# A change to a kernel

A Trainium2 kernel in raw Bass. Each change is traced through the code before it is run; then its result is given, and at the end why.

## The inputs

From the reference program:

~~~python
D_MODEL = 1024
BATCH = 1
SEQ = 256
DEPTH = 2
N_EVEN = (DEPTH + 1) // 2
N_ODD = DEPTH // 2
EPS = 1e-6
GLA_HEADS = 4
GLA_DK = 64
GLA_DV = 128
GLA_RANK = 16
GLA_TAU = 16.0
GLA_CHUNK = 64
GLA_QK = GLA_HEADS * GLA_DK
GLA_V = GLA_HEADS * GLA_DV
SWA_HEADS = 8
SWA_KV_HEADS = 2
SWA_HEAD_DIM = 64
SWA_GROUP = SWA_HEADS // SWA_KV_HEADS
WINDOW = 128
SWA_BLOCK = 128
SWA_Q = SWA_HEADS * SWA_HEAD_DIM
SWA_KV = SWA_KV_HEADS * SWA_HEAD_DIM
N_BUCKETS = 32
MAX_DISTANCE = 128
IN_SPLITS = (GLA_QK, GLA_QK, GLA_V, GLA_V, GLA_RANK, SWA_Q, SWA_KV, SWA_KV)
IN_COLS = GLA_QK + GLA_QK + GLA_V + GLA_V + GLA_RANK + SWA_Q + SWA_KV + SWA_KV
MIX_OUT = GLA_V + SWA_Q
POOL_WINDOWS = (2, 4, 8, 16)
POOL_GROUP = D_MODEL // 4
D_FF = 4 * D_MODEL
DEPTH_2 = 1
PLE_DIM = 256
MOBA_HEADS = 8
MOBA_HEAD_DIM = D_MODEL // 16
MOBA_WIDTH = MOBA_HEADS * MOBA_HEAD_DIM
MOBA_BLOCK = 256
MOBA_TOPK = 3
MOBA_Q_CHUNK = 64
RET_HEADS = 4
RET_HEAD_DIM = D_MODEL // 8
RET_CHUNK = 256
def setup_inputs(seed=0):
    out = dict(first_inputs(seed))
    for name, value in second_inputs(seed + 1).items():
        if name != "x":
            out[name + "_2"] = value
    return out
def setup_inputs(seed=0):
    import zlib
    import numpy as np
    out = dict(_drawn_inputs(seed))
    spreads = {}
    factors = {'gla_b_gate': 6.075,
     'gla_norm_w': 5.666,
     'attn_sinks': 8.0,
     'attn_norm_2': 3.161,
     'ret_norm_2': 7.448,
     'ffn_norm_2': 11.904,
     'conv_b_2': 31.371,
     'ple_norm_2': 200.0,
     'final_norm_2': 23.822,
     'p_2': 8.0,
     'w_ple_2': 8.0,
     'w_ple_gate_2': 8.0}
    for name, (base, spread) in spreads.items():
        noise = np.random.default_rng([zlib.crc32(name.encode()), seed]).standard_normal(out[name].shape)
        drawn = base * np.exp(spread * noise) if base else spread * noise
        out[name] = __import__('jax').numpy.asarray(drawn.astype(out[name].dtype))
    for name, factor in factors.items():
        out[name] = (out[name] * factor).astype(out[name].dtype)
    return out
~~~

## The kernel

This version passes the check below. Parts that the changes do not touch are left out, as marked.

~~~python
from contextlib import ExitStack
import concourse.bass as bass
from concourse import mybir
P = 128
F32 = mybir.dt.float32
F32R = mybir.dt.float32r
I32 = mybir.dt.int32
ALU = mybir.AluOpType
ACT = mybir.ActivationFunctionType
AX_X = mybir.AxisListType.X
S = 256
D = 1024
DT = D // P
COLS = 256
KT = 8
RAW = 4
FF = 4096
FF2 = 2816
F2T = FF2 // P
# ... lines 20 to 31 stand in the diff
HEADS = 8
NEG = -1e30
HANKEL = 384
POOL_PAD = 16
N_ATTN, N_OUT = 0, 9
# ... lines 37 to 43 left out
C_ID, C_ANTI, C_HOT, C_MASK, C_DIST, C_DECAY, C_CNT = 0, 128, 256, 384, 512, 768, 1792
C_ALL = C_CNT + 4 * POOL_PAD
V_NORM, V_ADAB, V_FINAL, V_ATTN2, V_FFN2, V_PLE2, V_FINAL2 = 0, 32, 128, 136, 144, 152, 160
V_RET, V_PSCALE, V_CONVB, V_GLAW, V_BGATE, V_CONVW, V_C = 168, 172, 180, 202, 203, 205, 271
# ... lines 48 to 53 left out
class Chain:
    def __init__(self, eng, sem):
        self.eng, self.sem, self.count, self.looped = eng, sem, 0, 0
    def __call__(self, ins):
        self.count += 1
        ins.then_inc(self.sem, 1)
        self.eng.wait_ge(self.sem, self.looped + self.count)
def build(nc, x, c, norm_w, ada_w, ada_b, attn_w_in, gla_w_gate, gla_b_gate, gla_norm_w, attn_sinks,
# ... lines 62 to 64 left out
    scratch = nc.dram_tensor("bias_rows", [HEADS, HANKEL], F32)
    def k_major(w):
        return w.rearrange("(t p) n -> p t n", p=P)
    w_in = k_major(attn_w_in[0])
# ... lines 69 to 78 left out
    ada = [k_major(ada_w[m // 2, m % 2]) for m in range(4)]
    ATTN_COLS = (2064, 1552, 0, 256, 1808, 512, 768, 1024, 1280)
    GLR_COL = 1536
    ctx = ExitStack()
    with ctx:
        def sb(name, shape, dt=F32, scope=ctx):
            return scope.enter_context(nc.sbuf_tensor(name, shape, dt))
        def sem(name):
            return ctx.enter_context(nc.semaphore(name))
# ... lines 88 to 96 left out
        X = sb("X", [P, DT, S])
        h_hi = sb("h_hi", [P, DT, S], F32R)
        h_lo = sb("h_lo", [P, DT, S], F32R)
        HN = [sb(f"HN{s}", [P, 2, S]) for s in range(2)]
# ... lines 101 to 103 left out
        rstd = sb("rstd", [P, S])
# ... lines 105 to 108 left out
        C = sb("C", [P, C_DECAY + 4 * POOL_PAD])
        V = sb("V", [P, V_ALL])
        c_silu = sb("c_silu", [P, DT])
        c_tmp = sb("c_tmp", [P, DT])
        MOD = sb("MOD", [P, 4, 3 * DT])
        GAIN = sb("GAIN", [P, 4, DT])
# ... lines 115 to 119 left out
        with ExitStack() as att:
            MIX = sb("MIX", [P, DT, S], F32, att)
            BIAS = sb("BIAS", [P, HEADS, S], F32, att)
            Q4 = sb("Q4", [P, 4, S], F32, att)
            K4 = sb("K4", [P, 4, S], F32, att)
            V4 = sb("V4", [P, 2, 512], F32, att)
            SS = sb("SS", [P, 2, 2, S], F32, att)
            PR = sb("PR", [P, 2, 2, S], F32, att)
            PT = sb("PT", [P, 2, 4, P], F32, att)
            stat = sb("stat", [P, 2, 8], F32, att)
            sinks = sb("sinks", [P, HEADS], F32, att)
            wide = sb("wide", [P, 8, 512], F32, att)
            GV = sb("GV", [P, 2, 512], F32, att)
            GG = sb("GG", [P, 4, S], F32, att)
            GE = sb("GE", [P, 4, S], F32, att)
            reset = sb("reset", [P, 2 * S], F32, att)
            ST = sb("ST", [P, HEADS_GLA, 3, P], F32, att)
            g_hi = sb("g_hi", [P, DT, 16], F32R, att)
            g_lo = sb("g_lo", [P, DT, 16], F32R, att)
            g_raw = sb("g_raw", [P, DT, 16], F32, att)
            w_gla = sb("w_gla", [16, S], F32, att)
            GL = sb("GL", [16, S], F32, att)
            rb = sb("rb", [32, HEADS], F32, att)
# ... lines 143 to 149 left out
        with ExitStack() as gated:
# ... lines 151 to 153 left out
            CV = sb("CV", [P, 2, S], F32, gated)
            GU = sb("GU", [P, 2, S], F32, gated)
            x_tok = sb("x_tok", [P, 2, D], F32, gated)
            orow = sb("orow", [P, 2, D], F32, gated)
            FIN2 = sb("FIN2", [P, D], F32, gated)
        relu = HN
        p_rows, p_hi, p_lo, ple = HN[0], e_hi[:, 0:2, :], e_lo[:, 0:2, :], e_rest
        SG = HN
# ... lines 162 to 168 stand in the diff
            wide[:, n, :].rearrange("p (t s) -> p t s", t=2) for n in range(8))
        RQ, RK, RG, RT = (
# ... lines 171 to 176 stand in the diff
        ident, anti = C[:, C_ID:C_ID + P], C[:, C_ANTI:C_ANTI + P]
        chunk_mask = C[:, C_MASK:C_MASK + P].bitcast(I32)
        C_CNT_AT = C_DECAY
        KET = wide[:, 3, :].rearrange("p (a s) -> p a s", a=4)
        AM = wide[:, 6:8, :].rearrange("p k (h s) -> p k h s", h=4)
        OSQ, RO = BIAS[:, 0:4, :], BIAS[:, 4:8, :]
# ... lines 183 to 192 left out
        def sems(*names):
            return [sem(n) for n in names]
        c_in, consts_in, vecs_in, x_in, small_in, glr_in, table_out, table_in, decay_in, p_in, out_done = sems(
            "c_in", "consts_in", "vecs_in", "x_in", "small_in", "glr_in", "table_out", "table_in", "decay_in",
# ... lines 197 to 203 stand in the diff
        a_free = sems(*(f"a_free{n}" for n in range(4)))
        down_half, down_free0, down_free1 = sems("down_half", "down_free0", "down_free1")
        dve_step, act_step, pe_step = sems("dve_step", "act_step", "pe_step")
        norm_ready, hhi_ready, h_ready, ssq_ready, rstd_ready, ms5_scaled = sems(
            "norm_ready", "hhi_ready", "h_ready", "ssq_ready", "rstd_ready", "ms5_scaled")
        e5_hi, e5_ready = sems("e5_hi", "e5_ready")
        pool_done = sem("pool_done")
        acc_clear, mod_ready, setup_ready, c_sigmoid = sems("acc_clear", "mod_ready", "setup_ready", "c_sigmoid")
        g_split, g_ready, max_ready, prob_ready, prob_scaled, mix_ready = sems(
            "g_split", "g_ready", "max_ready", "prob_ready", "prob_scaled", "mix_ready")
        z_ready, decay_ready, exp_ready, gla_ready, osq_ready, ors_ready = sems(
            "z_ready", "decay_ready", "exp_ready", "gla_ready", "osq_ready", "ors_ready")
        vt_ready, am_clear, st_first, gate_sigmoid = sems("vt_ready", "am_clear", "st_first", "gate_sigmoid")
        uhi_ready, u_ready, pool_normed, pool_shifted, pool_squared = sems(
            "uhi_ready", "u_ready", "pool_normed", "pool_shifted", "pool_squared")
        conv_ready, gelu_ready, fhi_ready, f_ready = sems("conv_ready", "gelu_ready", "fhi_ready", "f_ready")
        e6_hi, e6_ready, x_ready = sems("e6_hi", "e6_ready", "x_ready")
        phi_ready, ple_done, token_ms, token_rstd, rows_dve, rows_act = sems(
            "phi_ready", "ple_done", "token_ms", "token_rstd", "rows_dve", "rows_act")
        fin2_in, gate_half, row_ready, row_squared = sems("fin2_in", "gate_half", "row_ready", "row_squared")
# ... lines 224 to 231 left out
                take(f"turned{r}{v - 1}", 2)
            if v >= 2:
                take(f"att_out{r}{v - 2}", 3)
# ... lines 235 to 248 stand in the diff
        take_each(("sums1", 3), ("ms1", 2), ("gate1", 3),
                  ("scale2", 3), ("ms2", 2), ("shift2", 3), ("gate2", 0), ("sums3", 3), ("ms3", 2), ("gate3", 3),
                  ("ms4", 2), ("ms5", 3))
# ... lines 252 to 254 left out
        take_each(*((f"rs{h}", h % 2) for h in range(4)))
        take_each(("ro0", 2), ("ro1", 3), ("rm0", 0), ("rm1", 1), ("rv0", 2), ("rv1", 3), ("ms6", 2),
                  ("rows0", 2), ("rows1", 3), ("rows2", 2), ("ms7", 3), ("rows3", 2))
        def bank_empty(pe, name):
            bank, before = USE[name]
            if before:
                pe.wait_ge(a_free[bank], before)
            return A[bank]
        def bank_done(name, ins):
            ins.then_inc(a_full[USE[name][0]], 1)
        def bank_full(eng, name):
            bank, before = USE[name]
            eng.wait_ge(a_full[bank], before + 1)
            return A[bank]
        def bank_read(name, ins):
            ins.then_inc(a_free[USE[name][0]], 1)
# ... lines 271 to 277 stand in the diff
            return FDOWN_KT[(n - N_FDOWN) % 3] if N_FDOWN <= n < N_PLEG else KT
        block = ctx.enter_context(nc.Block())
        @block.sync
        def _(sp):
            def load(n, src, i=0):
                if n >= RAW:
                    sp.wait_ge(lo_done, n - RAW + 1 + i * 4)
                sp.dma_start(raw[n % RAW][:, 0:k_tiles(n), :], src).then_inc(raw_full[n % RAW], 16)
# ... lines 286 to 291 stand in the diff
                        (ada_b.rearrange("l s (t p) -> (l s t) p", p=P), 96, 0, 32)]
                at = 0
                for vec in (final_norm_w, attn_norm_2, ffn_norm_2, ple_norm_2, final_norm_2, ret_norm_2,
# ... lines 295 to 297 left out
                    rows.append((r, r.shape[0], 1, at))
                    at += r.shape[0]
# ... lines 300 to 320 stand in the diff
                for layer in range(2):
                    with sp.Fori(0, 4) as i:
                        for j in range(4):
                            load(N_UP[layer] + j, w_up1[layer][:, :, bass.ds(i * 4 * COLS + j * COLS, COLS)], i)
                    with sp.Fori(0, 4) as i:
                        for j in range(4):
                            load(N_DOWN[layer] + j,
                                 w_down1[layer][:, j * KT:(j + 1) * KT, bass.ds(i * COLS, COLS)], i)
                    if layer == 0:
                        load(N_POOL, w_pool)
                for j in range(14):
                    load(N_IN2 + j, w_in2[:, :, j * COLS:(j + 1) * COLS])
                    if j == 4:
                        sp.wait_ge(h_ready, 4 * SPLIT["n5"] + 1)
                        sp.dma_start(DECAY, shape_consts[:, C_DECAY:C_CNT].rearrange(
                            "p (h s) -> p h s", h=4)).then_inc(decay_in, 16)
                    if j == 5:
                        sp.wait_ge(h_ready, 4 * SPLIT["n5"] + 4)
                        sp.dma_start(p_rows[:, :, :], p_2[0, 0].rearrange("(k p) d -> p k d", p=P)
                                     ).then_inc(p_in, 16)
                sp.wait_ge(lo_done, N_PLE - RAW + 1)
                sp.dma_start(raw[N_PLE % RAW][:, :, :].rearrange("p (k g) n -> p k (g n)", k=2), w_ple
                             ).then_inc(raw_full[N_PLE % RAW], 16)
# ... lines 344 to 352 left out
                sp.wait_ge(e6_ready, 4)
# ... lines 354 to 359 left out
                for j in range(4):
                    load(N_PLEG + j, w_pleg[:, :, j * COLS:(j + 1) * COLS])
                for k, done in ((1, rows_dve), (0, rows_act)):
                    sp.wait_ge(done, 1)
                    sp.dma_start(out[0, k * P:(k + 1) * P, :], orow[:, k, :]).then_inc(out_done, 16)
                sp.wait_ge(out_done, 32)
        @block.gpsimd
        def _(pool):
# ... lines 368 to 386 stand in the diff
                pool.dma_start(ada_raw[ADA_SLOT[f]][:, :],
                               ada[m][:, bass.ds(i, 1), part * D:(part + 1) * D].rearrange(
                                   "p a n -> p (a n)")).then_inc(ada_full[ADA_SLOT[f]], 16)
            THIRDS = (((1, GATE), (2, SCALE), (2, SHIFT)), ((2, GATE), (3, SCALE), (3, SHIFT)))
            for q, (m, part) in enumerate(THIRDS[0]):
                pool.wait_ge(ada_used, ada_before(ADA_C + q))
                load(ADA_C + q, m, 0, part)
            bank_was_read(pool, "sums1")
            pool.memset(ada_acc[:, :, :], 0.0)
            pool.memset(late_acc[:, :, :], 0.0).then_inc(acc_clear, 1)
            with pool.Fori(1, DT) as i:
                for q, (m, part) in enumerate(THIRDS[0]):
                    pool.wait_ge(ada_used, i * 3 + (ADA_C + q - 2))
                    load_at(ADA_C + q, m, part, i)
            with pool.Fori(0, DT) as i:
                for q, (m, part) in enumerate(THIRDS[1]):
                    pool.wait_ge(ada_used, i * 3 + (ADA_D + q - 2))
                    load_at(ADA_D + q, m, part, i)
            bank_was_read(pool, "gate2")
            pool.memset(late_acc[:, GATE, :], 0.0).then_inc(acc_clear, 1)
            with pool.Fori(0, DT) as i:
                pool.wait_ge(ada_used, i + ADA_E)
                load_at(ADA_E, 3, GATE, i)
        @block.tensor
        def _(pe):
# ... lines 412 to 450 left out
            def early_block(n, u, ready, steps, norms=()):
# ... lines 452 to 454 left out
                for ks in (range(6), range(6, 8)):
                    for m in range(2):
                        cols = slice(m * P, m * P + P)
                        for k in ks:
# ... lines 459 to 462 left out
                            pe.matmul(o, wh, e_hi[:, k, :], start=m == 0 and k == 0, stop=False,
                                      skip_group_check=True)
                            pe.matmul(o, wh, e_lo[:, k, :], start=False, stop=False, skip_group_check=True)
                            last = pe.matmul(o, wl, e_hi[:, k, :], start=False, stop=k == 7,
                                             skip_group_check=True)
# ... lines 468 to 485 left out
            def mean_square(norm, squares=sq_sum):
                pe.wait_ge(ssq_ready, SQUARES[norm])
# ... lines 488 to 491 left out
            def add_sums(name, thirds, blocks):
                dst = bank_empty(pe, name)
                pe.wait_ge(ada_used, blocks)
                for n, (m, part) in enumerate(thirds):
                    for t in range(DT):
                        last = pe.matmul(dst[:, DT * n + t:DT * n + t + 1],
                                         sums_of(m, part)[:, part, t * P:(t + 1) * P],
                                         ones[:, 0:1], start=True, stop=True)
                bank_done(name, last)
# ... lines 501 to 539 left out
            bank_done("c", pe.transpose(bank_empty(pe, "c")[:, 0:DT], vrows[0:DT, 3, :], C[0:DT, C_ID:C_ID + DT]))
            def turn_x(q):
                dst = bank_empty(pe, f"x{q}")
                for t in range(2):
                    for k in range(2):
# ... lines 545 to 564 stand in the diff
                for m in range(2):
# ... lines 566 to 578 stand in the diff
            for t in range(DT):
                last = product(dst[0:16, 0:S], g_hi[:, t, :], g_lo[:, t, :], h_hi[:, t, :], h_lo[:, t, :],
                               t == 0, t == DT - 1)
            bank_done("glr", last)
            pe.wait_ge(vt_ready, 1)
            dst = bank_empty(pe, "vt")
            for k in range(2):
                last = pe.transpose(dst[:, k * P:k * P + P], VT[:, k * P:k * P + P], ident)
# ... lines 587 to 592 stand in the diff
                                 start=True, stop=True)
            bank_done("logits", last)
            pe.wait_ge(g_free[0], 1)
            pe.wait_ge(g_free[1], 1)
            scores(0, 0)
# ... lines 598 to 604 stand in the diff
            turned(0, 1)
            weighted(0, 0)
            second_half(3)
# ... lines 608 to 679 left out
            for m in range(2):
                bank_was_read(pe, f"go{m}")
                dst = bank_empty(pe, f"gm{m}")
                bank_done(f"gm{m}", pe.matmul(halves(dst), ones[:, :], OSQ[:, 2 * m:2 * m + 2, :],
                                              start=True, stop=True))
            second_half(8)
# ... lines 686 to 691 stand in the diff
            def up(layer):
                with pe.Fori(0, 4) as i:
                    for j in range(4):
# ... lines 695 to 735 left out
            add_sums("sums3", ((3, SHIFT), (3, SCALE)), ADA_E)
            dst = bank_empty(pe, "ms3")
            for g in range(4):
                pe.wait_ge(pool_squared, g + 1)
                for m in range(2):
                    last = pe.matmul(dst[:, 0:S], ones[:, :], pool_squares[g][:, m, :],
# ... lines 742 to 748 stand in the diff
                block_ready(N_IN2 + j)
                g_empty(U_IN2 + j)
                for m in range(2):
# ... lines 752 to 896 left out
        def _(dve):
            chain = Chain(dve, dve_step)
            ada_at = [0]
            def split_lo(n, i=0):
                k = k_tiles(n)
                dve.wait_ge(hi_done, n + 1 + i * 4)
                dve.tensor_tensor(w_lo[n % 2][:, 0:k, :], raw[n % RAW][:, 0:k, :],
                                  w_hi[n % 2][:, 0:k, :].bitcast(F32), ALU.subtract).then_inc(lo_done, 1)
            def ada_sum(f, m, k, part, i=0):
                if f in ADA_EARLY:
                    n = ADA_EARLY.index(f)
                    src = early[n]
                    dve.wait_ge(early_full[n], 16)
                else:
# ... lines 911 to 917 stand in the diff
                step = 2 if f >= ADA_E else 6
                dve.wait_ge(ada_used, f - since + 1 + i * step)
                dve.scalar_tensor_tensor(out=acc, in0=src, scalar=c_silu[:, bass.ds(i * 2 + k, 1)], in1=acc,
                                         op0=ALU.mult, op1=ALU.add).then_inc(ada_used, 1)
            def ada_next(count):
                for f in range(ada_at[0], ada_at[0] + count):
                    if f < ADA_B:
                        part, k = first_block(f)
                        ada_sum(f, 0, k, part)
                    else:
                        ada_sum(f, 1, (f - ADA_B) // 2, (SCALE, SHIFT)[f % 2])
                ada_at[0] += count
            THIRDS = (((1, GATE), (2, SCALE), (2, SHIFT)), ((2, GATE), (3, SCALE), (3, SHIFT)))
            def ada_pair(layer, n, i):
                m, part = THIRDS[layer][n % 3]
                ada_sum((ADA_C, ADA_D)[layer] + n, m, n // 3, part, i)
            def thirds(name, m, first, count):
                at = 3 * DT * m + DT * first
                src = bank_full(dve, name)
                bank_read(name, dve.tensor_tensor(
                    MOD[:, :, :].rearrange("p m n -> p (m n)")[:, at:at + DT * count], src[:, 0:DT * count],
                    V[:, V_ADAB + at:V_ADAB + at + DT * count], ALU.add))
                bank_was_read(dve, name)
            def factor(m):
                return dve.scalar_tensor_tensor(out=GAIN[:, m, :], in0=MOD[:, m, DT:2 * DT], scalar=1.0,
                                                in1=V[:, DT * m:DT * (m + 1)], op0=ALU.add, op1=ALU.mult)
            def modulation(m):
                thirds(f"sums{m}", m, SHIFT, 2)
                factor(m).then_inc(mod_ready, 1)
                dve.wait_ge(mod_ready, {1: 1, 3: 2}[m])
            ssq = [0]
            def add_squares(t, first):
# ... lines 950 to 956 left out
                dve.wait_ge(ssq_ready, ssq[0])
# ... lines 958 to 977 left out
            def residual_tile(phase, n, g, m, gate, i=0):
# ... lines 979 to 985 left out
                if gate is None:
                    part = HN[0][:, m, :]
                    dve.tensor_tensor(part, A[m][:, 0:S], rstd[:, :], ALU.mult).then_inc(free, 1)
# ... lines 989 to 1004 left out
            def low_pair(split, p, src, position=None, shift=None):
                position = p if position is None else position
                dve.wait_ge(hhi_ready, 4 * SPLIT[split] + position + 1)
                hi = h_hi[:, 2 * p:2 * p + 2, :].bitcast(F32)
                if shift is None:
                    ins = dve.tensor_tensor(h_lo[:, 2 * p:2 * p + 2, :], src, hi, ALU.subtract)
                else:
                    for m in range(2):
                        ins = dve.scalar_tensor_tensor(out=h_lo[:, 2 * p + m, :], in0=src[:, m, :],
                                                       scalar=shift[:, 2 * p + m:2 * p + m + 1],
                                                       in1=hi[:, m, :], op0=ALU.add, op1=ALU.subtract)
                ins.then_inc(h_ready, 1)
            def norm(split, k, gain, shift=None, roots=rstd, before_last=None):
                dve.wait_ge(rstd_ready, k + 1)
                for p in range(5):
                    if p < 4:
                        if p >= 2:
                            dve.wait_ge(h_ready, 4 * SPLIT[split] + p - 1)
                        if p == 3 and before_last:
                            before_last()
                        for m in range(2):
                            t = 2 * p + m
                            ins = dve.scalar_tensor_tensor(out=HN[p % 2][:, m, :], in0=X[:, t, :],
                                                           scalar=gain[:, t:t + 1], in1=roots[:, :],
                                                           op0=ALU.mult, op1=ALU.mult)
                        ins.then_inc(norm_ready, 1)
                    if p >= 1:
                        dve.wait_ge(norm_ready, 4 * NORMED[split] + p)
                        low_pair(split, p - 1, HN[(p - 1) % 2][:, :, :], shift=shift)
# ... lines 1034 to 1079 left out
            dve.memset(t8[:, :], NEG).then_inc(setup_ready, 1)
            dve.wait_ge(setup_ready, 1)
            chain(dve.memset(reset[:, :].rearrange("p (c j) -> p c j", j=64)[:, :, 0:1], 0.0))
            dve.wait_ge(c_sigmoid, 1)
            src = bank_full(dve, "c")
# ... lines 1085 to 1119 stand in the diff
                                           op1=ALU.subtract))
            chain(dve.tensor_scalar(GZ, GZ, 1.0 / 16.0, None, ALU.mult))
# ... lines 1122 to 1132 stand in the diff
            dve.wait_ge(g_free[3], 1)
            dve.tensor_tensor(GQ, GQ, EB, ALU.mult)
            dve.tensor_tensor(KE, GK, KE, ALU.mult)
            dve.tensor_tensor(GK, GK, ENB, ALU.mult).then_inc(gla_ready, 1)
            scaled(0, 3)
            ada_next(2)
            split_lo(6)
# ... lines 1140 to 1193 left out
            def gated_out(m):
                mix = MIX[:, 2 * m:2 * m + 2, :]
                dve.tensor_tensor(mix, mix, GG[:, 2 * m:2 * m + 2, :], ALU.mult).then_inc(mix_ready, 1)
                dve.wait_ge(mix_ready, m + 1)
            gate_of(0)
# ... lines 1199 to 1204 stand in the diff
                low_pair("mix0", m, MIX[:, 2 * m:2 * m + 2, :], position=2 + m)
            split_lo(10)
            for j in range(4):
                residual_pair(N_OUT + j, 9 + j, 2 * j, MOD[:, 0, 2 * DT:], squares=j < 3)
                if j < 3:
                    split_lo(N_OUT + j + 2)
                    ada_next(1)
# ... lines 1212 to 1269 left out
            dve.wait_ge(rstd_ready, 3)
# ... lines 1271 to 1281 left out
            for g in range(5):
                if g < 4:
# ... lines 1284 to 1300 left out
                    dve.tensor_tensor(hn[:, :, 0:POOL_PAD], head, H[:, tiles, POOL_PAD:2 * POOL_PAD],
                                      ALU.subtract).then_inc(norm_ready, 1)
                if g >= 1:
                    dve.wait_ge(norm_ready, 4 * NORMED["pool"] + g)
# ... lines 1305 to 1314 left out
            dve.wait_ge(rstd_ready, 5)
            bank_read("ms5", dve.tensor_tensor(ln_ms5[:, :], src[:, 0:S], rstd[:, :], ALU.mult))
            bank_was_read(dve, "ms5")
            dve.tensor_tensor(ln_ms5[:, :], ln_ms5[:, :], rstd[:, :], ALU.mult).then_inc(ms5_scaled, 1)
            dve.wait_ge(rstd_ready, 6)
# ... lines 1320 to 1437 left out
            for g in range(4):
# ... lines 1439 to 1446 left out
                dve.wait_ge(hhi_ready, 4 * SPLIT["n7"] + g + 1)
# ... lines 1448 to 1453 left out
            for j in range(4):
                cols = slice(j * COLS, (j + 1) * COLS)
                for k in range(2):
                    gate = SG[j % 2][:, k, :]
# ... lines 1458 to 1473 left out
        def _(act):
            chain = Chain(act, act_step)
            def split_hi(n, i=0):
                k = k_tiles(n)
                act.wait_ge(raw_full[n % RAW], 16 * (n // RAW + 1) + i * 16)
                if n >= 2:
                    act.wait_ge(block_used, n - 1 + i * 4)
                act.activation(w_hi[n % 2][:, 0:k, :], raw[n % RAW][:, 0:k, :], ACT.Copy
                               ).then_inc(hi_done, 1)
            def root(norm):
                src = bank_full(act, f"ms{norm}")
                bank_read(f"ms{norm}", act.activation(ln_ms[:, :], src[:, 0:S], ACT.Ln, bias=eps6[:, 0:1],
                                                      scale=1.0 / D))
                bank_was_read(act, f"ms{norm}")
                act.activation(rstd[:, :], ln_ms[:, :], ACT.Exp, scale=-0.5).then_inc(rstd_ready, 1)
            def high_norm(split, shift=None, before_last=None):
                for p in range(4):
                    if p == 3 and before_last is not None:
                        split_hi(before_last)
                    act.wait_ge(norm_ready, 4 * NORMED[split] + p + 1)
                    src = HN[p % 2]
                    if shift is None:
                        ins = act.activation(h_hi[:, 2 * p:2 * p + 2, :], src[:, :, :], ACT.Copy)
                    else:
                        for m in range(2):
                            t = 2 * p + m
                            ins = act.activation(h_hi[:, t, :], src[:, m, :], ACT.Identity,
                                                 bias=shift[:, t:t + 1])
                    ins.then_inc(hhi_ready, 1)
            def high_mix(p):
                act.activation(h_hi[:, 2 * p:2 * p + 2, :], MIX[:, 2 * p:2 * p + 2, :], ACT.Copy
                               ).then_inc(hhi_ready, 1)
            def leave(n, u, dst, scale=1.0):
                act.wait_ge(block_used, n + 1)
                act.activation(dst, halves(G[u % 4]), ACT.Copy, scale=scale).then_inc(g_free[u % 4], 1)
# ... lines 1509 to 1518 left out
            def probs(r, v):
                hp, keys = v // 2, S if v % 2 else P
                act.wait_ge(max_ready, ATT_UNITS * r + v + 1)
                for e in range(2):
# ... lines 1523 to 1526 left out
                    ins = act.activation(PR[:, v % 2, e, 0:keys], SS[:, v % 2, e, 0:keys], ACT.Exp,
                                         bias=nm, accum_out=stat[:, v % 2, 4 + e:5 + e])
# ... lines 1529 to 1538 left out
            def head_roots(names, eps, roots):
                for m, name in enumerate(names):
                    src = bank_full(act, name)
                    bank_read(name, act.activation(roots[m], halves(src), ACT.Ln, bias=eps[:, 0:1],
                                                   scale=1.0 / P))
                for m, name in enumerate(names):
                    bank_was_read(act, name)
                    act.activation(roots[m], roots[m], ACT.Exp, scale=-0.5).then_inc(ors_ready, 1)
            src = bank_full(act, "c")
            act.activation(c_tmp[:, :], src[:, 0:DT], ACT.Sigmoid).then_inc(c_sigmoid, 1)
            act.preload_act_table_set(ROOTS)
            for q in range(4):
# ... lines 1551 to 1565 stand in the diff
            act.activation(K4[:, 0, :], G[0][:, 0:S], ACT.Copy)
            act.activation(K4[64:128, 1, :], G[0][0:64, 0:S], ACT.Copy)
            act.activation(K4[0:64, 1, :], G[0][64:128, 0:S], ACT.Copy).then_inc(g_free[0], 1)
            split_hi(2)
            src = bank_full(act, "glr")
            bank_read("glr", act.activation(GL[:, :], src[0:16, 0:S], ACT.Copy))
            src = bank_full(act, "vt")
# ... lines 1573 to 1578 left out
            for m in range(2):
                act.activation(GZ[:, m, :], halves(src)[:, m, :], ACT.Identity,
                               bias=V[:, V_BGATE + m:V_BGATE + m + 1])
            for m in range(2):
                ins = act.activation(GA[:, m, :], halves(src)[:, m, :], ACT.Abs,
                                     bias=V[:, V_BGATE + m:V_BGATE + m + 1])
# ... lines 1585 to 1587 left out
            act.activation(GA, GA, ACT.Ln, bias=one[:, 0:1]).then_inc(z_ready, 1)
# ... lines 1589 to 1595 left out
            for m in range(2):
                for ch in range(4):
                    toks = slice(ch * 64, ch * 64 + 64)
                    ins = act.activation(KE[:, m, toks], GB[:, m, toks], ACT.Exp, scale=-1.0,
                                         bias=GB[:, m, ch * 64 + 63:ch * 64 + 64])
# ... lines 1601 to 1646 left out
            act.activation(GE[:, 0:2, :], GG[:, 0:2, :], ACT.Sigmoid).then_inc(gate_sigmoid, 1)
            prob_turned(0, 7)
            act.wait_ge(block_used, 9)
            act.activation(GE[:, 2:4, :], halves(G[0]), ACT.Sigmoid).then_inc(gate_sigmoid, 1)
# ... lines 1651 to 1665 left out
            act.activation(sq[:, :, :], X[:, 6:8, :], ACT.Square).then_inc(ssq_ready, 1)
# ... lines 1667 to 1670 left out
            def mlp(layer):
                start = chain.count
                with act.Fori(0, 4) as i:
                    chain.looped = i * 4
                    for j in range(4):
# ... lines 1676 to 1683 left out
                        act.activation(u_hi[:, bass.ds(i * 8 + 2 * j, 2), :], relu[j % 2][:, :, :],
                                       ACT.Copy).then_inc(uhi_ready, 1)
                chain.looped, chain.count = 0, start + 16
                with act.Fori(0, 4) as i:
                    for j in range(4):
                        if layer and j == 3:
                            for m in range(2):
                                act.wait_ge((down_free0, down_free1)[m], i + 7)
                                at = bass.ds(i * 2 + m, 1)
                                act.activation(e_hi[:, at, :].rearrange("p a s -> p (a s)"),
                                               X[:, at, :].rearrange("p a s -> p (a s)"), ACT.Identity,
                                               scale=gain5[:, at]).then_inc(e5_hi, 1)
# ... lines 1696 to 1699 left out
            for g in range(4):
                act.wait_ge(pool_normed, g + 1)
                for t in (2 * g, 2 * g + 1):
                    ins = act.activation(pad[0][:, t, POOL_PAD:], pad[0][:, t, POOL_PAD:], ACT.Identity,
                                         bias=MOD[:, 2, t:t + 1])
# ... lines 1705 to 1818 left out
            def gate(j, k):
# ... lines 1820 to 1826 left out
                act.activation(SG[j % 2][:, k, :], G[u % 4][:, 0:COLS], ACT.Sigmoid,
                               scale=t_rstd7[:, k:k + 1]).then_inc(g_free[u % 4], 1)
# ... lines 1829 to 1899 left out
~~~

## The check

Each version is built for the chip and then run in the instruction-level simulator with its race detector on. The run must end, and the outputs must be finite and agree with the reference within bounds. A version can fail by a data race, a semaphore race, a deadlock, NaN or inf, wrong values, a read of memory that it has not written, or a refusal by the build. The simulator fills memory that was never written with NaN and refuses most reads of bytes that still belong to an earlier tile.

## Change 1, to the kernel above

~~~diff
--- before.py
+++ after.py
@@ -20,12 +20,12 @@
 EPS = 1e-6
 GN_EPS = 1e-5
 def first_block(t):
-    return (1, 0, 2)[t // DT], t % DT
+    return (1, 2)[t // DT], t % DT
 SHIFT, SCALE, GATE = 0, 1, 2
-ADA_B, ADA_C, ADA_D, ADA_E = 24, 40, 64, 88
-ADA_EARLY = (3, 4, 5, 6, 7, 8, 19, 20)
-ADA_SLOT = [1 if f >= ADA_E else f % 3 for f in range(96)]
-ADA_LOADS = [sum(ADA_SLOT[e] == ADA_SLOT[f] and e not in ADA_EARLY for e in range(f + 1)) for f in range(96)]
+ADA_B, ADA_C, ADA_D, ADA_E, ADA_ALL = 16, 32, 56, 80, 88
+ADA_EARLY = (3, 4, 5, 6, 7, 11, 12)
+ADA_SLOT = [1 if f >= ADA_E else f % 3 for f in range(ADA_ALL)]
+ADA_LOADS = [sum(ADA_SLOT[e] == ADA_SLOT[f] and e not in ADA_EARLY for e in range(f + 1)) for f in range(ADA_ALL)]
 def ada_before(f):
     return max(e for e in range(f) if ADA_SLOT[e] == ADA_SLOT[f] and e not in ADA_EARLY) + 1
 HEADS_GLA = 4
@@ -162,7 +162,11 @@
         pool_squares = (sq_sum, sq, *HN)
         ln_ms5, rstd5 = sq[:, 0, :], sq[:, 1, :]
         early = [raw[1 + n // 2][:, 4 * (n % 2):4 * (n % 2) + 4, :].rearrange("p k n -> p (k n)")
-                 for n in range(6)] + [b[:, :, :].rearrange("p t s -> p (t s)") for b in (GE, GG)]
+                 for n in range(5)] + [b[:, :, :].rearrange("p t s -> p (t s)") for b in (GE, GG)]
+        shift_w = [b[:, :, :].rearrange("p t s -> p (t s)") for b in (Q4, K4, V4, GV)] + [
+            PT[:, :, :, :].rearrange("p a b s -> p (a b s)"),
+            wide[:, 4:6, :].rearrange("p a b -> p (a b)"), wide[:, 6:8, :].rearrange("p a b -> p (a b)"),
+            SS[:, :, :, :].rearrange("p a b s -> p (a b s)")]
         def sums_of(m, part):
             return late_acc if m == 3 or (m, part) == (2, GATE) else ada_acc
         GQ, GK, GZ, GA, GB, EB, ENB, KE = (
@@ -171,6 +175,7 @@
             wide[:, 2 * n:2 * n + 2, :].rearrange("p a b -> p (a b)").rearrange("p (t s) -> p t s", t=4)
             for n in range(4))
         x_rows = wide[:, 0:4, :].rearrange("p (k a) b -> p k (a b)", k=2)
+        HN0 = wide[:, 0:4, :].rearrange("p a (t s) -> p (a t) s", t=2)
         hankel = MIX
         t8 = SS[0:HEADS, :, :, :].rearrange("p a b s -> p (a b s)")[:, 0:HANKEL]
         vrows = PR[:, 0, :, :].rearrange("p a s -> p (a s)").rearrange("p (n s) -> p n s", n=4)
@@ -197,7 +202,9 @@
             "p_in", "out_done")
         raw_full = sems(*(f"raw_full{n}" for n in range(RAW)))
         ada_full = sems(*(f"ada_full{n}" for n in range(3)))
-        early_full = sems(*(f"early_full{n}" for n in range(8)))
+        early_full = sems(*(f"early_full{n}" for n in range(7)))
+        shift_full = sems(*(f"shift_full{n}" for n in range(DT)))
+        rb_in = sem("rb_in")
         hi_done, lo_done, block_used, ada_used = sems("hi_done", "lo_done", "block_used", "ada_used")
         g_free = sems(*(f"g_free{n}" for n in range(4)))
         a_full = sems(*(f"a_full{n}" for n in range(4)))
@@ -235,14 +242,13 @@
         def take_each(*names):
             for name, bank in names:
                 take(name, bank)
-        take_each(("c", 1), ("vecs", 0), ("table", 1), ("x0", 2), ("x1", 3), ("x2", 0), ("x3", 1),
-                  ("ms0", 2), ("scale0", 3), ("flip0", 1), ("flip1", 2), ("flip2", 3), ("flip3", 0),
-                  ("shift0", 1))
+        take_each(("c", 1), ("table", 0), ("shift0", 3), ("x0", 2), ("x1", 1), ("x2", 0), ("x3", 2), ("vecs", 1),
+                  ("ms0", 0), ("flip0", 2), ("flip1", 1), ("flip2", 0), ("flip3", 2), ("scale0", 1))
         S0, T0, V0 = ([f"{name}0{v}" for v in range(ATT_UNITS)] for name in ("scores", "turned", "att_out"))
         for bank, names in (
                 (0, (S0[0], S0[2], S0[4], S0[6], "go0", "gm0")),
                 (1, (S0[1], S0[3], "gs0", S0[5], S0[7], "gm1")),
-                (2, ("glr", "gate0", *T0[0:3], "kend", *T0[3:5], "ds0", T0[5], "go1", *T0[6:8])),
+                (2, ("glr", *T0[0:3], "kend", *T0[3:5], "ds0", T0[5], "go1", *T0[6:8], "gate0")),
                 (3, ("vt", "logits", *V0[0:2], "gs1", *V0[2:4], "ds1", "ds2", *V0[4:8]))):
             for name in names:
                 take(name, bank)
@@ -271,7 +277,6 @@
         def bank_was_read(eng, name):
             bank, before = USE[name]
             eng.wait_ge(a_free[bank], before + 1)
-        THIRD = {"shift": SHIFT, "scale": SCALE, "gate": GATE}
         SPLIT = {"n0": 0, "mix0": 1, "n1": 2, "pool": 3, "n3": 4, "n5": 5, "mix1": 6, "n7": 7}
         NORMED = {"n0": 0, "n1": 1, "pool": 2, "n3": 3, "n5": 4}
         def k_tiles(n):
@@ -286,6 +291,7 @@
             with nc.allow_non_contiguous_dma(reason="weight blocks"):
                 sp.dma_start(C[:, 0:C_DECAY], shape_consts[:, 0:C_DECAY]).then_inc(consts_in, 16)
                 sp.dma_start(vrows[0:DT, 3, :], c[0].rearrange("(t p) -> t p", p=P)).then_inc(c_in, 16)
+                sp.dma_start(rb[:, :], rel_bias).then_inc(rb_in, 16)
                 sp.dma_start(x_rows, x[0].rearrange("(k p) d -> p k d", p=P)).then_inc(x_in, 16)
                 sp.dma_start(C[:, C_DECAY:], shape_consts[:, C_CNT:C_ALL]).then_inc(small_in, 16)
                 rows = [(norm_w.rearrange("l s (t p) -> (l s t) p", p=P), 32, 0, 0),
@@ -300,21 +306,20 @@
                 rows.append((conv_w_2[0].rearrange("j (t p) -> (j t) p", p=P), 3 * F2T, 2, 0))
                 for r, count, slot, at in rows:
                     sp.dma_start(vrows[at:at + count, slot, :], r).then_inc(vecs_in, 16)
-                sp.dma_start(rb[:, :], rel_bias).then_inc(small_in, 16)
+                bank_was_read(sp, "table")
+                sp.dma_start(scratch.ap(), t8[:, :]).then_inc(table_out, 16)
                 sp.dma_start(w_gla[:, :], gla_w_gate[0]).then_inc(small_in, 16)
                 sp.dma_start(sinks[:, :], bass.AP(attn_sinks.tensor, attn_sinks.offset, [[0, P], [1, HEADS]])
                              ).then_inc(small_in, 16)
                 sp.dma_start(g_raw[:, :, :], w_in[:, :, GLR_COL:GLR_COL + 16]).then_inc(glr_in, 16)
-                bank_was_read(sp, "table")
-                sp.dma_start(scratch.ap(), t8[:, :]).then_inc(table_out, 16)
-                load(N_ATTN, w_in[:, :, ATTN_COLS[0]:ATTN_COLS[0] + COLS])
                 sp.wait_ge(table_out, 16)
-                sp.wait_ge(ada_used, 10)
                 sp.dma_start(hankel[:, :, :],
                              bass.AP(scratch, 0, [[1, P], [HANKEL, HEADS], [1, S]])).then_inc(table_in, 16)
+                load(N_ATTN, w_in[:, :, ATTN_COLS[0]:ATTN_COLS[0] + COLS])
+                sp.wait_ge(shift_full[DT - 2], 16)
                 for j, col in enumerate(ATTN_COLS[1:], 1):
                     if j < RAW:
-                        sp.wait_ge(ada_used, (14, 16, 16)[j - 1])
+                        sp.wait_ge(ada_used, (5, 7, 8)[j - 1])
                     load(N_ATTN + j, w_in[:, :, col:col + COLS])
                 for j in range(4):
                     load(N_OUT + j, w_out1[:, :, j * COLS:(j + 1) * COLS])
@@ -368,19 +373,31 @@
             def load(f, m, k, part):
                 pool.dma_start(ada_raw[ADA_SLOT[f]][:, :], ada[m][:, k, part * D:(part + 1) * D]).then_inc(
                     ada_full[ADA_SLOT[f]], 16)
-            for f in range(3 * DT):
+            def load_first(f):
                 part, k = first_block(f)
                 if f in ADA_EARLY:
                     n = ADA_EARLY.index(f)
                     pool.dma_start(early[n], ada[0][:, k, part * D:(part + 1) * D]).then_inc(early_full[n], 16)
-                    continue
-                if f >= 9:
+                    return
+                if f >= 3:
                     pool.wait_ge(ada_used, ada_before(f))
                 load(f, 0, k, part)
+            def load_shift(k):
+                pool.dma_start(shift_w[k], ada[0][:, k, SHIFT * D:(SHIFT + 1) * D]).then_inc(shift_full[k], 16)
+            for scales, shifts in (((0, 1), (0,)), ((2, 3), (1,)), ((4, 5), (2,)), ((6, 7), (3, 4, 5, 6, 7))):
+                for f in scales:
+                    load_first(f)
+                for k in shifts:
+                    if k == DT - 1:
+                        pool.wait_ge(table_out, 16)
+                    load_shift(k)
+            pool.wait_ge(raw_full[1], 16)
+            for f in range(DT, ADA_B):
+                load_first(f)
             for f in range(ADA_B, ADA_C):
                 pool.wait_ge(ada_used, ada_before(f))
                 load(f, 1, (f - ADA_B) // 2, (SCALE, SHIFT)[f % 2])
-                if f == 28:
+                if f == ADA_B + 4:
                     bank_was_read(pool, "kend")
                     pool.memset(AM, 0.0).then_inc(am_clear, 1)
             def load_at(f, m, part, i):
@@ -545,20 +562,28 @@
                         last = pe.transpose(dst[:, t * S + k * P:t * S + k * P + P],
                                             x_rows[:, k, (2 * q + t) * P:(2 * q + t + 1) * P], ident)
                 bank_done(f"x{q}", last)
+            shift_dst = bank_empty(pe, "shift0")
+            def shift_tile(k):
+                pe.wait_ge(shift_full[k], 16)
+                for t in range(DT):
+                    last = pe.matmul(shift_dst[:, t:t + 1], shift_w[k][:, t * P:(t + 1) * P],
+                                     c_silu[:, k:k + 1], start=k == 0 and t == 0, stop=k == DT - 1,
+                                     skip_group_check=True)
+                return last
+            pe.wait_ge(rb_in, 16)
+            bank_done("table", pe.matmul(bank_empty(pe, "table")[0:HEADS, 0:P], rb[:, :],
+                                         C[0:32, C_HOT:C_HOT + P], start=True, stop=True))
+            bank_was_read(pe, "c")
             pe.wait_ge(x_in, 16)
-            turn_x(0)
-            turn_x(1)
+            for q in range(4):
+                turn_x(q)
+            shift_tile(0)
             pe.wait_ge(vecs_in, 16 * 13)
             dst = bank_empty(pe, "vecs")
             for slot, count, at in ((0, P, 0), (1, 77, 128), (2, 3 * F2T, V_CONVW)):
                 last = pe.transpose(dst[:, at:at + count], vrows[0:count, slot, :],
                                     C[0:count, C_ID:C_ID + count])
             bank_done("vecs", last)
-            pe.wait_ge(small_in, 64)
-            bank_done("table", pe.matmul(bank_empty(pe, "table")[0:HEADS, 0:P], rb[:, :],
-                                         C[0:32, C_HOT:C_HOT + P], start=True, stop=True))
-            turn_x(2)
-            turn_x(3)
             dst = bank_empty(pe, "ms0")
             for q in range(4):
                 pe.wait_ge(ssq_ready, q + 1)
@@ -566,13 +591,18 @@
                     last = pe.matmul(dst[:, 0:S], ones[:, :], pool_squares[q][:, m, :],
                                      start=q == 0 and m == 0, stop=q == 3 and m == 1)
             bank_done("ms0", last)
-            add_sums("scale0", ((0, SCALE),), DT)
+            shift_tile(1)
             pe.wait_ge(table_in, 16)
             for q in range(4):
                 dst = bank_empty(pe, f"flip{q}")
                 bank_done(f"flip{q}", pe.matmul(halves(dst), anti, hankel[:, 2 * q:2 * q + 2, :],
                                                 start=True, stop=True))
-            add_sums("shift0", ((0, SHIFT),), 2 * DT)
+            shift_tile(2)
+            shift_tile(3)
+            add_sums("scale0", ((0, SCALE),), DT)
+            for k in range(4, DT):
+                last = shift_tile(k)
+            bank_done("shift0", last)
             feature_block(0, 0, split="n0")
             pe.wait_ge(g_ready, 1)
             dst = bank_empty(pe, "glr")
@@ -587,6 +617,7 @@
             bank_done("vt", last)
             feature_block(1, 1)
             bank_was_read(pe, "glr")
+            pe.wait_ge(small_in, 48)
             dst = bank_empty(pe, "logits")
             for m in range(2):
                 last = pe.matmul(dst[:, m * S:m * S + S], w_gla[:, m * P:m * P + P], GL[:, :],
@@ -598,7 +629,6 @@
             first_half(2)
             scores(0, 1)
             second_half(2)
-            add_sums("gate0", ((0, GATE),), ADA_B)
             scores(0, 2)
             first_half(3)
             turned(0, 0)
@@ -686,6 +716,7 @@
             turned(0, 7)
             weighted(0, 6)
             weighted(0, 7)
+            add_sums("gate0", ((0, GATE),), ADA_B)
             for j in range(4):
                 feature_block(N_OUT + j, 9 + j, split="mix0" if j == 0 else None,
                               order=(4, 5, 6, 7, 0, 1, 2, 3))
@@ -742,7 +773,7 @@
                                      start=g == 0 and m == 0, stop=g == 3 and m == 1)
             bank_done("ms3", last)
             up(1)
-            add_sums("gate3", ((3, GATE),), 96)
+            add_sums("gate3", ((3, GATE),), ADA_ALL)
             down(1)
             early_block(N_IN2, U_IN2, e5_ready, (2, 4, 6, 8), ((4,), (5, HN[1])))
             for j in (1, 2):
@@ -911,7 +942,7 @@
                     src = ada_raw[ADA_SLOT[f]][:, :]
                     dve.wait_ge(ada_full[ADA_SLOT[f]], 16 * ADA_LOADS[f] + i * 32)
                 acc = sums_of(m, part)[:, part, :]
-                if m < 2 and k == 0 and part != GATE or f == 2 * DT:
+                if m < 2 and k == 0 and part != GATE or f == DT:
                     dve.tensor_scalar(acc, src, c_silu[:, 0:1], None, ALU.mult).then_inc(ada_used, 1)
                     return
                 since = 3 if ADA_C <= f < ADA_E else 2 if ADA_B <= f < ADA_C else 1
@@ -1085,35 +1116,43 @@
             ins = dve.tensor_tensor(c_silu[:, :], c_tmp[:, :], src[:, 0:DT], ALU.mult)
             bank_read("c", ins)
             bank_was_read(dve, "c")
-            ada_next(5)
+            src = bank_full(dve, "table")
+            bank_read("table", dve.tensor_copy(t8[:, P:2 * P], src[0:HEADS, 0:P]))
+            ada_next(4)
             src = bank_full(dve, "vecs")
             bank_read("vecs", dve.tensor_copy(V[:, 0:V_C], src[:, 0:V_C]))
-            src = bank_full(dve, "table")
-            bank_read("table", dve.tensor_copy(t8[:, P:2 * P], src[0:HEADS, 0:P]))
             bank_was_read(dve, "vecs")
             dve.tensor_tensor(final_sq[:, :], V[:, V_FINAL:V_FINAL + DT], V[:, V_FINAL:V_FINAL + DT], ALU.mult)
             dve.tensor_tensor(gain5[:, :], V[:, V_FINAL:V_FINAL + DT], V[:, V_ATTN2:V_ATTN2 + DT], ALU.mult)
-            ada_next(7)
+            ada_next(4)
             dve.wait_ge(g_split, 1)
             dve.tensor_tensor(g_lo[:, :, :], g_raw[:, :, :], g_hi[:, :, :].bitcast(F32), ALU.subtract
                               ).then_inc(g_ready, 1)
+            split_lo(0)
             thirds("scale0", 0, SCALE, 1)
-            factor(0)
-            split_lo(0)
-            ada_next(4)
+            chain(factor(0))
+            ssq[0] = 4
+            dve.wait_ge(rstd_ready, 1)
+            for p in range(4):
+                for t in (2 * p, 2 * p + 1):
+                    ins = dve.scalar_tensor_tensor(out=HN0[:, t, :], in0=X[:, t, :], scalar=GAIN[:, 0, t:t + 1],
+                                                   in1=rstd[:, :], op0=ALU.mult, op1=ALU.mult)
+                ins.then_inc(norm_ready, 1)
             thirds("shift0", 0, SHIFT, 1)
-            ssq[0] = 4
-            norm("n0", 0, GAIN[:, 0, :], MOD[:, 0, 0:DT])
+            for p in range(4):
+                dve.wait_ge(norm_ready, p + 1)
+                low_pair("n0", p, HN0[:, 2 * p:2 * p + 2, :], shift=MOD[:, 0, 0:DT])
             split_lo(1)
             ada_next(3)
             split_lo(2)
-            ada_next(5)
+            ada_next(2)
             for q in range(4):
                 bank_was_read(dve, f"flip{q}")
-            dve.wait_ge(small_in, 64)
+            dve.wait_ge(small_in, 48)
             biased(0, 0)
             split_lo(3)
             scaled(0, 0)
+            ada_next(1)
             biased(0, 1)
             dve.wait_ge(z_ready, 1)
             chain(dve.scalar_tensor_tensor(out=GZ, in0=GZ, scalar=0.0, in1=GA, op0=ALU.min,
@@ -1122,11 +1161,10 @@
             dve.tensor_tensor_scan(wide[:, 4, :], reset[:, :], wide[:, 2, :], 0.0, ALU.mult, ALU.add
                                    ).then_inc(decay_ready, 1)
             scaled(0, 1)
-            thirds("gate0", 0, GATE, 1)
             biased(0, 2)
             split_lo(4)
             scaled(0, 2)
-            ada_next(1)
+            ada_next(3)
             biased(0, 3)
             split_lo(5)
             dve.wait_ge(exp_ready, 1)
@@ -1199,6 +1237,7 @@
             gated_out(0)
             low_pair("mix0", 2, MIX[:, 4:6, :], position=0)
             gate_of(1)
+            thirds("gate0", 0, GATE, 1)
             low_pair("mix0", 3, MIX[:, 6:8, :], position=1)
             gated_out(1)
             for m in range(2):
@@ -1551,15 +1590,19 @@
                 src = bank_full(act, f"x{q}")
                 act.activation(pool_squares[q][:, :, :], halves(src), ACT.Square).then_inc(ssq_ready, 1)
                 bank_read(f"x{q}", act.activation(X[:, 2 * q:2 * q + 2, :], halves(src), ACT.Copy))
-            act.wait_ge(glr_in, 16)
-            act.activation(g_hi[:, :, :], g_raw[:, :, :], ACT.Copy).then_inc(g_split, 1)
-            split_hi(0)
             root(0)
             for q in range(4):
                 src = bank_full(act, f"flip{q}")
                 bank_read(f"flip{q}", act.activation(BIAS[:, 2 * q:2 * q + 2, :], halves(src), ACT.Copy))
+            act.wait_ge(glr_in, 16)
+            act.activation(g_hi[:, :, :], g_raw[:, :, :], ACT.Copy).then_inc(g_split, 1)
+            split_hi(0)
             bank_was_read(act, "shift0")
-            high_norm("n0", MOD[:, 0, 0:DT])
+            for p in range(4):
+                act.wait_ge(norm_ready, p + 1)
+                for t in (2 * p, 2 * p + 1):
+                    ins = act.activation(h_hi[:, t, :], HN0[:, t, :], ACT.Identity, bias=MOD[:, 0, t:t + 1])
+                ins.then_inc(hhi_ready, 1)
             split_hi(1)
             act.wait_ge(block_used, 1)
             act.activation(VT, G[0][:, S:2 * S], ACT.Copy).then_inc(vt_ready, 1)
~~~

### Trace

1. Hunks in order:
- Constants: the shift blocks of `ada[0]` leave the ADA list; ADA_B..E become 16, 32, 56, 80, with ADA_ALL 88; ADA_EARLY has seven entries.
- Buffers: `early` shrinks; `shift_w` views Q4, K4, V4, GV, PT, wide[4:6], wide[6:8], SS; HN0 views wide[0:4].
- Semaphores: seven early_full, eight shift_full, rb_in.
- Banks: start-up order redone; gate0 goes last in bank 2's attention list. `THIRD` is removed.
- sync: rb, table_out, hankel, N_ATTN order; ada_used waits 5, 7, 8.
- gpsimd: `load_first`, `load_shift`, wait on raw_full[1], AM memset at f = 20.
- tensor: `shift_tile` in bank 3; table, x, vecs, flips, scale0 reordered; small_in 48; gate0 moved; gate3 waits ADA_ALL.
- vector: reset at f == DT, new start sequence, HN0 norm, ada_next counts, gate0 moved.
- scalar: root(0) and flips before g_hi; HN0 read for n0.

2. ADA counts. `first_block` gives SCALE for f 0..7, GATE for 8..15. Resets: f=0 (SCALE), f=8 by `f == DT`, f=16 and 17 as m=1, k=0. f=16 overwrites ada_acc SCALE, but `thirds("scale0")` earlier on vector waits for PE's sums. f=18 waits ada_used 17, so f=16 is complete. Closed.

3. Slots. Direct loads: f=0,1,2 in slots 0,1,2. f=8 (slot 2) waits 3, f=9 waits 1, f=10 waits 2, f=13 (slot 1) waits 11, f=14 waits 9, f=15 waits 10, f=16 waits 14. Each equals the previous user of that slot plus one. Loop C: f=32+q+3i waits f-2, the use of f-3. Loop D is alike from 56. For E, f=80 in slot 1 follows f=79 (79%3=1) and waits 80. Six blocks per trip give two loads per slot, matching `i * 32`.

4. Early buffers. f=3,4 are in raw[1], 5,6 in raw[2], 7 in raw[3]; sync reloads these at ada_used 5, 7, 8. f=11,12 are in GE and GG. Vector's counts are 4, 8, 11, 13, so both are consumed before `split_lo(3)`, where the old 19 and 20 were consumed too. Later: 14, then 17 = ADA_B+1, as the old 25 = 24+1. The hidden `ada_next` calls thus start from the same relative place.

5. Does the new pool order deadlock? f=0..7 and shifts 0..6 need no wait. Shift 7 waits table_out, which sync issues after vector's table copy; that needs only consts_in, c, rb, PE and scalar's Sigmoid of c. Vector reaches 8 after the vecs copy, whose DMAs sync issues before the table wait. f=8 is wanted only after `split_lo(1)`. No cycle.

6. Shift buffers. SS holds t8: memset, copy and the outgoing DMA all precede table_out 16, for which pool waits. All eight buffers are [P,1024] fp32 views. They are read before `bank_done("shift0", last)`; vector's `biased` writes SS after `thirds("shift0")`, and scalar writes K4 after `bank_was_read(act, "shift0")`. AM is cleared only after kend is read, later on PE. x_rows is wide[0:4], disjoint from 4:8.

7. PSUM group. Only k=0, t=0 has start. By the Trainium skill's PSUM page, that clears the written bits of the whole bank for the quadrants written, and a later matmul without the flag overwrites where clear and adds where set. So columns 1..7 overwrite at k=0 and add for k=1..7. Does another group enter bank 3 meanwhile? The order there is shift0, vt; table is bank 0, c/x1/vecs/flip1/scale0 bank 1, x0/x3/flip0/flip3 bank 2, x2/ms0/flip2 bank 0. None does, and PE's issue order matches each bank's list. c_silu is covered by `bank_was_read(pe, "c")`.

8. small_in. Its increments are now C small, w_gla, sinks: 48. PE's logits and vector both wait 48; rb has rb_in and C_HOT comes with consts_in, needed already for C_ID. Any other waiter in left-out lines cannot be seen; the visible 64s are all changed.

9. HN0 and X. Vector now normalises before shift0 arrives. Is X complete? `thirds("scale0")` waits on PE, which earlier waited for x3's read (flip0, bank 2), x2's (ms0), x1's (vecs), and x0's (x3). All four copies of X are therefore ordered, and x_rows' transposes precede HN0's write. `chain(factor(0))` covers GAIN, rstd_ready 1 covers rstd. norm_ready, hhi_ready and h_ready each get four. The wide[0:4] tiles are rewritten as GQ, GZ and so on after block 0, which needs the n0 split.

10. Start-up waits across engines. Vector waits g_split, raised after scalar's four flips; those need PE's flips and table_in, none needing scale0's reader. PE's scale0 waits ada_used 8, reached before g_split. shift0 then follows tiles 4..7, and k=7 is loaded. No engine waits in a circle.

11. hankel loses `sp.wait_ge(ada_used, 10)`. Was anything guarded in MIX? No early or shift buffer lies in MIX, and scratch is read after table_out 16. The wait guarded no printed access.

12. gate0. PE sums it after weighted(0,7), bank 2 after turned(0,7), as listed. It reads ada_acc GATE at ada_used 16; that part is cleared only after sums1 is read, which follows on PE. Vector's `thirds("gate0")` sits before low_pair 3 and gated_out(1); PE's weighted(0,7) precedes the N_OUT blocks that need those. The printed vector lines after it evacuate no attention output, so no cycle shows; `gate_of` and lines 1651 on are left out. MOD gate is ready before residual_pair.

13. Weighing: no fault is found. The riskiest access is shift_w[7] over t8 in SS, closed by `pool.wait_ge(table_out, 16)` before and by vector's `bank_full` on shift0 after. The remaining doubt lies in unseen memsets or waits on the borrowed buffers. The forecast is that the version passes.

Verdict before the run: it passes the check (chance of passing: 84 in 100).

### Result

The version passed the check. It also gave the right result on a Trainium2 chip.

## Why change 1 passed

A near version failed with a data race:

~~~text
RaceCondition: Single-core race (core 0)
WRITE(BIAS) without proper synchronization with prior op WRITE(BIAS) that updates shift_full5 to 16, but this WRITE only waited on shift_full5 >= 0. The prior op is SDMA packets on SWDGE queue 0 (qPoolDynamic) engines 0,1,2,3,4,5,6,7,8,9,10,11,12,13,14,15 (#13 on engine 0).
Prior Instruction I-408 :  PL DMACopy out=[dt.float32@BIAS_set:[[2048, 128], [1, 1024]]] in=[dt.float32@in_ada_w_dram_set+1966080:[[3072, 128], [1, 1024]]] queue=qPoolDynamic mode=Copy oob_is_err=True cce_op=AluOpType.bypass single_packet=False ant_dge_precooked=False  update:S[shift_full5]+=16
[cut]
~~~

From that version to this one:

~~~diff
--- before.py
+++ after.py
@@ -158,5 +158,4 @@
             FIN2 = sb("FIN2", [P, D], F32, gated)
         relu = HN
-        BIAS2 = BIAS[:, 0:4, :].rearrange("p h s -> p (h s)")
         p_rows, p_hi, p_lo, ple = HN[0], e_hi[:, 0:2, :], e_lo[:, 0:2, :], e_rest
         SG = HN
@@ -166,6 +165,7 @@
                  for n in range(5)] + [b[:, :, :].rearrange("p t s -> p (t s)") for b in (GE, GG)]
         shift_w = [b[:, :, :].rearrange("p t s -> p (t s)") for b in (Q4, K4, V4, GV)] + [
-            PT[:, :, :, :].rearrange("p a b s -> p (a b s)"), BIAS2,
-            wide[:, 4:6, :].rearrange("p a b -> p (a b)"), wide[:, 6:8, :].rearrange("p a b -> p (a b)")]
+            PT[:, :, :, :].rearrange("p a b s -> p (a b s)"),
+            wide[:, 4:6, :].rearrange("p a b -> p (a b)"), wide[:, 6:8, :].rearrange("p a b -> p (a b)"),
+            SS[:, :, :, :].rearrange("p a b s -> p (a b s)")]
         def sums_of(m, part):
             return late_acc if m == 3 or (m, part) == (2, GATE) else ada_acc
@@ -389,4 +389,6 @@
                     load_first(f)
                 for k in shifts:
+                    if k == DT - 1:
+                        pool.wait_ge(table_out, 16)
                     load_shift(k)
             pool.wait_ge(raw_full[1], 16)
@@ -941,5 +943,5 @@
                     dve.wait_ge(ada_full[ADA_SLOT[f]], 16 * ADA_LOADS[f] + i * 32)
                 acc = sums_of(m, part)[:, part, :]
-                if m < 2 and k == 0 and part != GATE or f == 2 * DT:
+                if m < 2 and k == 0 and part != GATE or f == DT:
                     dve.tensor_scalar(acc, src, c_silu[:, 0:1], None, ALU.mult).then_inc(ada_used, 1)
                     return
~~~

The riskiest part is where the eight SHIFT blocks of weights wait for `shift_tile`. PE reads blocks 4 to 7 only after all four flips and `scale0`, so a borrowed buffer must have no other write between its DMA and that read.

The near version put block 5 in `BIAS2`, half of BIAS. Its message names the DMA into BIAS that raises `shift_full5`, with source offset 1966080 = 5·128·3072, and a later WRITE(BIAS) that waited only for `shift_full5 >= 0`. That write is likely scalar's flip copy `act.activation(BIAS[:, 2 * q:2 * q + 2, :]` for q = 0 or 1. It needs only the flip banks, and PE issues the flips before it waits for `shift_full[5]`. The rule, from message and code, is that a later write must be ordered after the DMA's completion.

Here block 5 sits in wide[4:6], and SS takes block 7. SS holds t8 first, so `pool.wait_ge(table_out, 16)` keeps the block behind the outgoing table DMA. PE's `pe.wait_ge(shift_full[k], 16)`, then `bank_done("shift0", last)` and vector's `thirds("shift0", 0, SHIFT, 1)`, hold back the later writes to SS. The changed reset `f == DT` also starts GATE with a plain multiply; no run shows the old condition failing.

The trace in hindsight. The forecast was right. Step 6 decided it: it gave the first and later owners of SS and found both waits. It did not name the early BIAS flip writes as the hazard that the borrowed buffers avoid, though step 10 has the flips free of `scale0`'s reader and tiles 4..7 after `scale0`. Recounted: 16 first blocks and ADA_ALL 88; vector counts 4, 8, 11, 13, 14, 17; raw buffers free at 5, 7, 8; slot waits 3, 1, 2, 11, 9, 10, 14; small_in 48. Steps 8 and 12 left doubts on left-out lines (other small_in waiters, `gate_of`); the pass settles them for the simulator, and the chip result was right too.

To carry over. When DMA'd weights borrow idle buffers, list every other write to each buffer up to the block's last read, and check that each earlier use ends before the DMA and each later write waits for the read, above all where the reader was moved later.
